# A change to a kernel

A Trainium2 kernel in Tile. Each change is traced through the code before it is run; then its result is given, and at the end why.

## The inputs

From the reference program:

~~~python
D_MODEL = 2048
BATCH = 1
SEQ = 512
DEPTH = 1
CHUNK = 64
D_MIX = D_MODEL
D_HGRN = D_MIX // 2
HGRN_HEAD_DIM = 128
HGRN_HEADS = D_HGRN // HGRN_HEAD_DIM
D_SSM = D_MIX - D_HGRN
SSM_HEAD_DIM = 64
SSM_HEADS = D_SSM // SSM_HEAD_DIM
SSM_GROUPS = 4
SSM_HPG = SSM_HEADS // SSM_GROUPS
SSM_STATE = 128
SSM_CONV = 4
SSM_CONV_DIM = D_SSM + 2 * SSM_GROUPS * SSM_STATE
D_IN_PROJ = 4 * D_HGRN + D_SSM + SSM_CONV_DIM + SSM_HEADS
D_FF = 5632
FFN_CONV = 3
N_MOD = 6
EPS = 1e-6
DT_MIN = 1e-3
DT_MAX = 1e-1
A_MIN = 1.0
A_MAX = 16.0
kernel_name = 'hybrid_hgrn2_ssd_convffn_adaln'
_first_inputs = setup_inputs
_narrow_inputs = setup_inputs
~~~

The reference program's inputs, by name, type and shape:

~~~text
x: float32 [1, 512, 2048]
c: float32 [1, 2048]
w_mod: float32 [1, 2048, 12288]
b_mod: float32 [1, 12288]
norm1_w: float32 [1, 2048]
w_in: float32 [1, 2048, 7184]
hgrn_lb: float32 [2, 1024]
hgrn_gnorm_w: float32 [1, 1024]
ssd_conv_w: float32 [1, 4, 2048]
ssd_conv_b: float32 [1, 2048]
ssd_dt_bias: float32 [1, 16]
ssd_a_log: float32 [1, 16]
ssd_d: float32 [1, 16]
ssd_norm_w: float32 [1, 1024]
w_out: float32 [1, 2048, 2048]
norm2_w: float32 [1, 2048]
ffn_w_up: float32 [1, 2048, 11264]
ffn_conv_w: float32 [1, 3, 11264]
ffn_conv_b: float32 [1, 11264]
ffn_w_down: float32 [1, 5632, 2048]
final_norm_w: float32 [2048]
~~~

## The kernel

This version passes the check below. Parts that the changes do not touch are left out, as marked.

~~~python
from contextlib import ExitStack
import concourse.bass as bass
from concourse import mybir
from concourse._compat import with_exitstack
from concourse.masks import make_identity
F32 = mybir.dt.float32
F32R = mybir.dt.float32r
I8 = mybir.dt.int8
AF = mybir.ActivationFunctionType
ALU = mybir.AluOpType
PSUM = bass.MemoryType.PSUM
P = 128
S = 512
NT = S // P
D = 2048
KT = D // P
DH = 1024
HEADS = 8
GROUPS = 4
HPG = 4
HD = 64
DFF = 5632
NF = DFF // P
EPS = 1e-6
C_Q, C_F, C_V, C_G, C_Z, C_X, C_B, C_C, C_DT = 0, 1024, 2048, 3072, 4096, 5120, 6144, 6656, 7168
SEGMENTS = ((0, 0, 2), (1, 0, 4), (0, 2, 6), (1, 4, 8), (0, 6, 12), (1, 8, 16), (0, 12, 16))
LEVELS = (1, 2, 4, 8, 16, 32, 64)
@with_exitstack
def hybrid_block_kernel(
# ... lines 30 to 34 left out
):
# ... lines 36 to 38 left out
    wmod, win, wout, wup, wdn = w_mod[0], w_in[0], w_out[0], ffn_w_up[0], ffn_w_down[0]
    cst = ctx.enter_context(tc.tile_pool(name="cst", bufs=1))
    big = ctx.enter_context(tc.tile_pool(name="big", bufs=15))
    wst = ctx.enter_context(tc.tile_pool(name="wst", bufs=3))
    modp = ctx.enter_context(tc.tile_pool(name="modp", bufs=3))
    tmp = ctx.enter_context(tc.tile_pool(name="tmp", bufs=10))
    sml = ctx.enter_context(tc.tile_pool(name="sml", bufs=3))
    psa = ctx.enter_context(tc.tile_pool(name="psa", bufs=6, space=PSUM))
    psm = ctx.enter_context(tc.tile_pool(name="psm", bufs=2, space=PSUM))
    uid = [0]
    def nm(s):
        uid[0] += 1
        return f"{s}_{uid[0]}"
    def E(dtype=F32, name="e"):
        return big.tile([P, 2048], dtype, tag="e", name=nm(name))
    def T(name="t", dtype=F32):
        return tmp.tile([P, 512], dtype, tag="t", name=nm(name))
    def ACC(name="acc"):
        return psa.tile([P, 512], F32, tag="acc", name=nm(name))
    def MIS(name="mis"):
        return psm.tile([P, 512], F32, tag="mis", name=nm(name))
    def SM(cols, name="s"):
        return sml.tile([P, cols], F32, tag=f"s{cols}", name=nm(name))
    def CT(shape, name, dtype=F32):
        return cst.tile(shape, dtype, tag=name, name=name)
    V, A, G, PE = nc.vector, nc.scalar, nc.gpsimd, nc.tensor
    def bc(ap, shape):
        return ap.unsqueeze(len(ap.shape)).broadcast_to(shape)
    ident = CT([P, P], "ident")
# ... lines 68 to 74 left out
    V.tensor_copy(out=tri64, in_=tri)
# ... lines 76 to 81 left out
    V.tensor_copy(out=l1m[0:64, 0:64], in_=suf[0:64, 0:64])
    V.tensor_scalar(out=l1m[64:128, 64:128], in0=tri[64:128, 64:128], scalar1=-1.0, scalar2=None, op0=ALU.mult)
# ... lines 84 to 86 left out
    one8 = tmp.tile([P, 256], I8, tag="t", name="one8")
    V.memset(one8, 1)
    for h in LEVELS:
        nb = P // (2 * h)
        m = CT([P, 256], f"lm{h}", I8)
        G.affine_select(out=m, in_=one8, pattern=[[0, 4], [-2 * h, nb], [0, h]], base=0,
                        channel_multiplier=1, compare_op=ALU.is_ge, fill=0.0)
        G.affine_select(out=m, in_=m, pattern=[[0, 4], [2 * h, nb], [0, h]], base=h - 1,
                        channel_multiplier=-1, compare_op=ALU.is_ge, fill=0.0)
        lmask[h] = m
    def vec_t(parts, name):
        rows = T(name + "r")
        n = sum(k for _, k in parts)
        r = 0
        for ap, k in parts:
            nc.scalar.dma_start(out=rows[r:r + k, 0:P], in_=ap)
            r += k
        ps = MIS()
        PE.transpose(out=ps[:, 0:n], in_=rows[0:n, 0:P], identity=ident[0:n, 0:n])
        t = CT([P, n], name)
        V.tensor_copy(out=t, in_=ps[:, 0:n])
        return t
    def r1(ap):
        return ap.rearrange("o (r p) -> (o r) p", p=P)
    def r2(ap):
        return ap.rearrange("o w (r p) -> (o w r) p", p=P)
    cT = vec_t([(r1(c), KT)], "cT")
    csig = SM(KT)
    A.activation(out=csig, in_=cT, func=AF.Sigmoid)
    V.tensor_tensor(out=cT, in0=cT, in1=csig, op=ALU.mult)
    p1 = vec_t([(r1(b_mod), 96), (r1(norm1_w), 16), (r1(norm2_w), 16)], "p1")
    bT, n1T, n2T = p1[:, 0:96], p1[:, 96:112], p1[:, 112:128]
    p2 = vec_t([(r1(hgrn_gnorm_w), 8), (r1(ssd_norm_w), 8), (r2(ssd_conv_w), 64), (r1(ssd_conv_b), 16),
                (hgrn_lb.rearrange("l (r p) -> (l r) p", p=P), 16)], "p2")
    gnT, snT, cwT, cbT = p2[:, 0:8], p2[:, 8:16], p2[:, 16:80], p2[:, 80:96]
    lb0, lb1 = p2[:, 96:104], p2[:, 104:112]
    lmx = SM(8)
    V.tensor_tensor(out=lmx, in0=lb0, in1=lb1, op=ALU.max)
    lbT, omlT = CT([P, 8], "lbT"), CT([P, 8], "omlT")
    le0, le1 = SM(8), SM(8)
    V.tensor_tensor(out=le0, in0=lb0, in1=lmx, op=ALU.subtract)
    V.tensor_tensor(out=le1, in0=lb1, in1=lmx, op=ALU.subtract)
    A.activation(out=le0, in_=le0, func=AF.Exp)
    A.activation(out=le1, in_=le1, func=AF.Exp)
    V.tensor_tensor(out=le1, in0=le1, in1=le0, op=ALU.add)
    V.reciprocal(out=le1, in_=le1)
    V.tensor_tensor(out=lbT, in0=le0, in1=le1, op=ALU.mult)
    V.tensor_scalar(out=omlT, in0=lbT, scalar1=-1.0, scalar2=1.0, op0=ALU.mult, op1=ALU.add)
    dtb = CT([16, 1], "dtb")
    nc.scalar.dma_start(out=dtb, in_=ssd_dt_bias.rearrange("o h -> h o"))
    an = CT([16, 1], "an")
    nc.scalar.dma_start(out=an, in_=ssd_a_log.rearrange("o h -> h o"))
    A.activation(out=an, in_=an, func=AF.Exp)
    V.tensor_scalar(out=an, in0=an, scalar1=-1.0, scalar2=None, op0=ALU.mult)
    dskip = CT([P, 16], "dskip")
    nc.scalar.dma_start(out=dskip, in_=ssd_d[0].partition_broadcast(P))
    def wchunk(dram, k0, nk, pieces):
        raw = wst.tile([P, 2, 512], F32, tag="raw", name=nm("raw"))
        hi = wst.tile([P, 2, 512], F32R, tag="hi", name=nm("whi"), bufs=2)
        lo = wst.tile([P, 2, 512], F32R, tag="lo", name=nm("wlo"), bufs=2)
        o = w = 0
        parts = []
        for c0, n in pieces:
            nc.sync.dma_start(
                out=raw[:, 0:nk, o:o + n],
                in_=dram[k0 * P:(k0 + nk) * P, c0:c0 + n].rearrange("(k p) n -> p k n", p=P))
            if n < P:
                shp = [P, nk, P // n, n]
                parts.append((hi[:, 0:nk, o:o + P].rearrange("p k (r n) -> p k r n", n=n),
                              lo[:, 0:nk, o:o + P].rearrange("p k (r n) -> p k r n", n=n),
                              raw[:, 0:nk, o:o + n].unsqueeze(2).broadcast_to(shp)))
            else:
                w = o + n
            o += n
        if w:
            parts.insert(0, (hi[:, 0:nk, 0:w], lo[:, 0:nk, 0:w], raw[:, 0:nk, 0:w]))
        with tc.high_priority(offset=600):
            for h_, l_, r_ in parts:
                A.copy(out=h_, in_=r_)
                V.tensor_tensor(out=l_, in0=r_, in1=h_.bitcast(F32), op=ALU.subtract)
        return hi, lo
    def mm3(ps, lh, ll, rh, rl, first, last):
        PE.matmul(out=ps, lhsT=lh, rhs=rh, start=first, stop=False)
        PE.matmul(out=ps, lhsT=lh, rhs=rl, start=False, stop=False)
        PE.matmul(out=ps, lhsT=ll, rhs=rh, start=False, stop=last)
    def mod_acc(u):
        acc = modp.tile([P, 512], F32, tag="macc", name=nm("macc"), bufs=2)[:, 0:256]
        for q in range(4):
            m = modp.tile([P, 4, 256], F32, tag="m", name=nm("m"))
            nc.sync.dma_start(out=m, in_=wmod[q * 512:(q + 1) * 512, u * 256:(u + 1) * 256].rearrange(
                "(k p) n -> p k n", p=P))
            for k in range(4):
                kt = 4 * q + k
                if kt == 0:
                    V.tensor_scalar(out=acc, in0=m[:, k, :], scalar1=cT[:, kt:kt + 1], scalar2=None, op0=ALU.mult)
                else:
                    V.scalar_tensor_tensor(out=acc, in0=m[:, k, :], scalar=cT[:, kt:kt + 1], in1=acc,
                                           op0=ALU.mult, op1=ALU.add)
        return acc
    modT = CT([P, 64], "modT")
    MCOL = {0: 0, 1: 16, 3: 32, 4: 48}
    def mod_col(part, j2):
        acc = mod_acc(part * 8 + j2)
        ps = MIS()
        for i in range(2):
            PE.matmul(out=ps[:, i:i + 1], lhsT=acc[:, i * P:(i + 1) * P], rhs=ones[:, 0:1], start=True, stop=True)
        k = 2 * j2
        o = MCOL[part] + k
        V.tensor_tensor(out=modT[:, o:o + 2], in0=ps[:, 0:2], in1=bT[:, part * 16 + k:part * 16 + k + 2], op=ALU.add)
        if part in (1, 4):
            nT = n1T if part == 1 else n2T
            V.scalar_tensor_tensor(out=modT[:, o:o + 2], in0=modT[:, o:o + 2], scalar=1.0, in1=nT[:, k:k + 2],
                                   op0=ALU.add, op1=ALU.mult)
    def mod_pair(j2):
        acc = modp.tile([P, 512], F32, tag="macc", name=nm("macc"), bufs=2)
        for q in range(8):
            m = modp.tile([P, 2, 512], F32, tag="m", name=nm("m"))
            for i, part in enumerate((1, 0)):
                c0 = part * D + j2 * 256
                nc.sync.dma_start(out=m[:, :, i * 256:(i + 1) * 256],
                                  in_=wmod[q * 256:(q + 1) * 256, c0:c0 + 256].rearrange("(k p) n -> p k n", p=P))
            for k in range(2):
                kt = 2 * q + k
                if kt == 0:
                    V.tensor_scalar(out=acc, in0=m[:, k, :], scalar1=cT[:, kt:kt + 1], scalar2=None, op0=ALU.mult)
                else:
                    V.scalar_tensor_tensor(out=acc, in0=m[:, k, :], scalar=cT[:, kt:kt + 1], in1=acc,
                                           op0=ALU.mult, op1=ALU.add)
        ps = MIS()
        for i in range(4):
            PE.matmul(out=ps[:, i:i + 1], lhsT=acc[:, i * P:(i + 1) * P], rhs=ones[:, 0:1], start=True, stop=True)
        k = 2 * j2
        V.tensor_tensor(out=modT[:, 16 + k:18 + k], in0=ps[:, 0:2], in1=bT[:, 16 + k:18 + k], op=ALU.add)
        V.scalar_tensor_tensor(out=modT[:, 16 + k:18 + k], in0=modT[:, 16 + k:18 + k], scalar=1.0,
                               in1=n1T[:, k:k + 2], op0=ALU.add, op1=ALU.mult)
        V.tensor_tensor(out=modT[:, k:k + 2], in0=ps[:, 2:4], in1=bT[:, k:k + 2], op=ALU.add)
    gates = {}
    def gate_tile(part):
        g = modp.tile([P, 2048], F32, tag="gate", name=nm("gate"), bufs=1)
        nc.scalar.dma_start(out=g, in_=b_mod[0, part * D:(part + 1) * D].partition_broadcast(P))
        gates[part] = g
    def mod_row(part, j2):
        acc = mod_acc(part * 8 + j2)
        ps = MIS()
        PE.matmul(out=ps[:, 0:256], lhsT=ones, rhs=acc, start=True, stop=True)
        g = gates[part][:, j2 * 256:(j2 + 1) * 256]
        V.tensor_tensor(out=g, in0=g, in1=ps[:, 0:256], op=ALU.add)
    def rstd_of(ssq, n, width):
        ms = SM(n, "ms")
        V.tensor_scalar(out=ms, in0=ssq, scalar1=1.0 / width, scalar2=EPS, op0=ALU.mult, op1=ALU.add)
        r = SM(n, "rstd")
        G.tensor_tensor(out=r, in0=ms, in1=expo[:, 0:n], op=ALU.pow)
        return r
    def rstd_bcast(rs):
        ps = MIS()
        for t in range(NT):
            PE.matmul(out=ps[:, t * P:(t + 1) * P], lhsT=rs[:, t:t + 1].broadcast_to([P, P]), rhs=ident,
                      start=True, stop=True)
        b = T("rstdb")
        A.copy(out=b, in_=ps)
        return b
    def transposed_one(src, dst, q, t, evac):
        ps = MIS()
        for j in range(4):
            PE.transpose(out=ps[:, j * P:(j + 1) * P], in_=src[:, (4 * q + j) * P:(4 * q + j + 1) * P], identity=ident)
        o = dst.rearrange("p (j s) -> p j s", j=4)[:, :, t * P:(t + 1) * P]
        i = ps.rearrange("p (j s) -> p j s", j=4)
        if evac % 2:
            A.copy(out=o, in_=i)
        else:
            V.tensor_copy(out=o, in_=i)
    def transposed(src_tiles, dst, q, evac):
        for t in range(NT):
            transposed_one(src_tiles[t], dst, q, t, t + evac)
    def modulate(src, kt, rb, a, sh, hi, lo):
        t = T("hm")
        V.scalar_tensor_tensor(out=t, in0=src, scalar=a, in1=rb, op0=ALU.mult, op1=ALU.mult)
        A.activation(out=hi, in_=t, func=AF.Identity, bias=sh)
        V.scalar_tensor_tensor(out=lo, in0=t, scalar=sh, in1=hi.bitcast(F32), op0=ALU.add, op1=ALU.subtract)
    xs_ = []
    for t in range(NT):
        xt = E(name="x")
        nc.sync.dma_start(out=xt, in_=xd[t * P:(t + 1) * P, :])
        xs_.append(xt)
    xT = [E(name="xT") for _ in range(4)]
    for t in range(NT):
        pq = SM(4, "pq")
        for j in range(4):
            junk = T("junk")
            A.activation(out=junk, in_=xs_[t][:, j * 512:(j + 1) * 512], func=AF.Square, accum_out=pq[:, j:j + 1])
        sq = SM(1, "sq")
        V.tensor_reduce(out=sq, in_=pq, op=ALU.add, axis=mybir.AxisListType.X)
        r = rstd_of(sq, 1, D)
        V.tensor_scalar(out=xs_[t], in0=xs_[t], scalar1=r, scalar2=None, op0=ALU.mult)
        for q in range(4):
            transposed_one(xs_[t], xT[q], q, t, q + t)
    hhi = [None] * KT
    hlo = [None] * KT
    htiles = {}
    def h_slot(kt):
        q, j = divmod(kt, 4)
        if j == 0:
            htiles[q] = (E(F32R, "hhi"), E(F32R, "hlo"))
        hi, lo = htiles[q]
        hhi[kt], hlo[kt] = hi[:, j * 512:(j + 1) * 512], lo[:, j * 512:(j + 1) * 512]
    def make_h1(kt):
        h_slot(kt)
        t = T("hm")
        src = xT[kt // 4][:, (kt % 4) * 512:(kt % 4 + 1) * 512]
        A.activation(out=t, in_=src, func=AF.Identity, scale=modT[:, 16 + kt:17 + kt], bias=modT[:, kt:kt + 1])
        A.copy(out=hhi[kt], in_=t)
        V.tensor_tensor(out=hlo[kt], in0=t, in1=hhi[kt].bitcast(F32), op=ALU.subtract)
    def make_h2(kt, src, rb):
        h_slot(kt)
        modulate(src, kt, rb, modT[:, 48 + kt:49 + kt], modT[:, 32 + kt:33 + kt], hhi[kt], hlo[kt])
    ytile = []
    def yv(t):
        return ytile[t // 2].rearrange("p (t f) -> p t f", t=2)[:, t % 2, :]
    xbc = {}
    def ssd_block(ps, g, which):
        ch = {0: 2 * g, 1: 2 * g + 1, 2: 8 + g, 3: 12 + g}[which]
        y = T("cy")
        A.activation(out=y, in_=ps, func=AF.Identity, scale=cwT[:, 48 + ch:49 + ch], bias=cbT[:, ch:ch + 1])
        for k in (1, 2, 3):
            V.scalar_tensor_tensor(out=y[:, k:], in0=ps[:, :S - k], scalar=cwT[:, (3 - k) * 16 + ch:(3 - k) * 16 + ch + 1],
                                   in1=y[:, k:], op0=ALU.mult, op1=ALU.add)
        sg = T("csg")
        A.activation(out=sg, in_=y, func=AF.Sigmoid)
        V.tensor_tensor(out=xbc[g][:, which, :], in0=y, in1=sg, op=ALU.mult)
# ... lines 316 to 318 left out
    e3 = CT([P, 3, 64], "e3")
    def ssd_dt(ps):
        n = 16
        xb, r, e, z, z2, p = (T(s) for s in ("xb", "re", "en", "zz", "z2", "pp"))
        xb, r, e, z, z2, p = (t[0:n, :] for t in (xb, r, e, z, z2, p))
        A.activation(out=xb, in_=ps[0:n, :], func=AF.Identity, bias=dtb)
        V.scalar_tensor_tensor(out=e, in0=xb, scalar=-1.0, in1=xb, op0=ALU.mult, op1=ALU.min)
        A.activation(out=e, in_=e, func=AF.Exp)
        V.tensor_scalar(out=z, in0=e, scalar1=2.0, scalar2=None, op0=ALU.add)
        V.reciprocal(out=z, in_=z)
        V.tensor_tensor(out=z, in0=z, in1=e, op=ALU.mult)
        V.tensor_tensor(out=z2, in0=z, in1=z, op=ALU.mult)
        V.tensor_scalar(out=p, in0=z2, scalar1=1.0 / 19, scalar2=None, op0=ALU.mult)
        for k in (17, 15, 13, 11, 9, 7, 5, 3):
            V.scalar_tensor_tensor(out=p, in0=p, scalar=1.0 / k, in1=z2, op0=ALU.add, op1=ALU.mult)
        V.scalar_tensor_tensor(out=p, in0=p, scalar=1.0, in1=z, op0=ALU.add, op1=ALU.mult)
        V.tensor_scalar(out=r, in0=xb, scalar1=0.0, scalar2=None, op0=ALU.max)
        V.scalar_tensor_tensor(out=r, in0=p, scalar=2.0, in1=r, op0=ALU.mult, op1=ALU.add)
        V.tensor_scalar(out=xb, in0=r, scalar1=an, scalar2=None, op0=ALU.mult)
        pt = MIS()
        for t in range(NT):
            PE.transpose(out=pt[:, t * 16:(t + 1) * 16], in_=r[:, t * P:(t + 1) * P], identity=ident[0:16, 0:16])
            PE.transpose(out=pt[:, 64 + t * 16:64 + (t + 1) * 16], in_=xb[:, t * P:(t + 1) * P], identity=ident[0:16, 0:16])
        V.tensor_copy(out=dtt, in_=pt[:, 0:64])
        V.tensor_copy(out=dta, in_=pt[:, 64:128])
        pc = MIS()
        for i, m in enumerate((tri, suf, ones, tri64, l1m)):
            PE.matmul(out=pc[:, i * 64:(i + 1) * 64], lhsT=m, rhs=dta, start=True, stop=True)
        A.activation(out=e3.rearrange("p a b -> p (a b)"), in_=pc[:, 0:192], func=AF.Exp)
        V.tensor_scalar(out=negb[:, :, :, 0].rearrange("p h c -> p c h"),
                        in0=pc[:, 192:256].rearrange("p (c h) -> p c h", h=16),
                        scalar1=-1.0, scalar2=None, op0=ALU.mult)
        V.tensor_copy(out=negb[:, :, :, 1].rearrange("p h c -> p c h"),
                      in_=pc[:, 256:320].rearrange("p (c h) -> p c h", h=16))
    def ssd_mix(g):
# ... lines 354 to 357 left out
        dt3 = dtt.rearrange("p (c h) -> p c h", h=16)
        hs = slice(4 * g, 4 * g + 4)
        if not ytile:
            ytile.extend([E(name="y"), E(name="y")])
        ea = E(name="xdt")
        xdt = ea[:, 0:1024].rearrange("p (c f) -> p c f", c=4)
        xdec = ea[:, 1024:2048].rearrange("p (c f) -> p c f", c=4)
        bt = T("bt").rearrange("p (c n) -> p c n", c=4)
        cbm = T("cbm").rearrange("p (c t) -> p c t", c=4)
        mt = E(name="mm").rearrange("p (h c t) -> p h c t", h=4, c=4)
        for cp in range(2):
            ps = MIS()
            for cc in range(2):
# ... lines 371 to 385 left out
        ps = MIS()
        for t in range(NT):
            PE.transpose(out=ps[:, t * P:(t + 1) * P], in_=xb[:, 2, t * P:(t + 1) * P], identity=ident)
        A.copy(out=bt, in_=ps.rearrange("p (c f) -> p c f", c=4))
        ps = MIS()
# ... lines 391 to 393 left out
        V.tensor_tensor(out=cbm, in0=ps.rearrange("p (c t) -> p c t", c=4),
                        in1=tri.unsqueeze(1).broadcast_to([P, 4, P]), op=ALU.mult)
        for h in range(4):
            hh = 4 * g + h
            ps = MIS()
            for cch in range(4):
                PE.matmul(out=ps[:, cch * P:(cch + 1) * P],
                          lhsT=dta[:, cch * 16 + hh:cch * 16 + hh + 1].broadcast_to([P, P]), rhs=tri64,
                          start=True, stop=True)
            m = mt[:, h, :, :].rearrange("p c (b t) -> p (c b) t", b=2)
            V.tensor_tensor(out=m, in0=ps.rearrange("p (a t) -> p a t", a=8),
                            in1=bc(negb[:, hh, :, :].rearrange("p c b -> p (c b)"), [P, 8, 64]), op=ALU.add)
            mf = mt[:, h, :, :].rearrange("p c t -> p (c t)")
            V.tensor_scalar(out=mf, in0=mf, scalar1=0.0, scalar2=None, op0=ALU.min)
            A.activation(out=mf, in_=mf, func=AF.Exp)
            V.tensor_tensor(out=mf, in0=mf, in1=cbm.rearrange("p c t -> p (c t)"), op=ALU.mult)
        hprev = None
        for cch in range(4):
            ps = MIS()
            for h in range(4):
                PE.matmul(out=ps[:, h * HD:(h + 1) * HD], lhsT=mt[:, h, cch, :],
                          rhs=xdt[:, cch, h * HD:(h + 1) * HD], start=True, stop=True)
            if cch > 0:
                PE.matmul(out=ps[:, 256:512], lhsT=xb[:, 3, cch * P:(cch + 1) * P], rhs=hprev, start=True, stop=True)
            yo = yv(cch)[:, g * 256:(g + 1) * 256]
            if cch > 0:
# ... lines 420 to 438 left out
    vtiles = {}
    orstd = CT([P, 8, 4], "orstd")
    def ov(t):
        return otile[t // 2].rearrange("p (t f) -> p t f", t=2)[:, t % 2, :]
    def hgrn_f(ps, h):
        f, k = T("F"), T("K")
        A.activation(out=f, in_=ps, func=AF.Sigmoid)
        V.tensor_scalar(out=f, in0=f, scalar1=omlT[:, h:h + 1], scalar2=lbT[:, h:h + 1], op0=ALU.mult, op1=ALU.add)
        A.activation(out=k, in_=ps, func=AF.Sigmoid, scale=-1.0)
        V.tensor_scalar(out=k, in0=k, scalar1=omlT[:, h:h + 1], scalar2=None, op0=ALU.mult)
        return f, k
    def hgrn_q(ps):
        q = T("q")
        A.activation(out=q, in_=ps, func=AF.Sigmoid)
        V.tensor_tensor(out=q, in0=q, in1=ps, op=ALU.mult)
        return q
    def hgrn_mix(h, f, k, q):
        vt = vtiles[h // 4].rearrange("p (c n) -> p c n", c=4)[:, :, (h % 4) * P:(h % 4 + 1) * P]
        att = T("att")
        ps = MIS()
        for cch in range(4):
            sl = slice(cch * P, (cch + 1) * P)
            PE.matmul(out=ps[:, sl], lhsT=k[:, sl], rhs=q[:, sl], start=True, stop=True)
        V.tensor_tensor(out=att.rearrange("p (c t) -> p c t", c=4), in0=ps.rearrange("p (c t) -> p c t", c=4),
                        in1=ident.unsqueeze(1).broadcast_to([P, 4, P]), op=ALU.mult)
        qd = T("Q")
        V.tensor_tensor(out=qd, in0=q, in1=f, op=ALU.mult)
        tt = T("T")
        tcur, toff = f, 0
        for lv in LEVELS:
            nb = S // (2 * lv)
            ps = MIS()
            npc = P // (2 * lv)
# ... lines 472 to 477 left out
            V.copy_predicated(out=av, mask=lmask[lv].rearrange("p (b j) -> p b j", j=lv),
                              data=ps[:, 0:256].rearrange("p (b j) -> p b j", j=lv))
            tv = tcur.rearrange("p (b two) -> p b two", two=2)
            V.tensor_tensor(out=qv[:, :, 1, :], in0=qv[:, :, 1, :], in1=bc(tv[:, :, 0], [P, nb, lv]), op=ALU.mult)
            V.tensor_tensor(out=kv[:, :, 0, :], in0=kv[:, :, 0, :], in1=bc(tv[:, :, 1], [P, nb, lv]), op=ALU.mult)
            tn = tt[:, toff:toff + nb]
            toff += nb
            V.tensor_tensor(out=tn, in0=tv[:, :, 0], in1=tv[:, :, 1], op=ALU.mult)
            tcur = tn
        kt_ = T("Kt")
        ps = MIS()
        for cch in range(4):
            PE.transpose(out=ps[:, cch * P:(cch + 1) * P], in_=k[:, cch * P:(cch + 1) * P], identity=ident)
        A.copy(out=kt_, in_=ps)
        po = MIS()
        st = None
        for cch in range(4):
# ... lines 495 to 509 left out
        for cch in range(4):
# ... lines 511 to 515 left out
        V.tensor_copy(out=orstd[:, h, :], in_=r)
    def feat_group(pieces, blocks, chunk_src=win, kts=range(0, KT, 2), accs=None, span=(0, KT)):
        accs = accs or [ACC() for _ in blocks]
        for k0 in kts:
            hi, lo = wchunk(chunk_src, k0, 2, pieces)
            for kk in range(2):
                kt = k0 + kk
                for a_, b_ in zip(accs, blocks):
                    lh, ll = hi[:, kk, b_], lo[:, kk, b_]
                    mm3(a_, lh, ll, hhi[kt], hlo[kt], kt == span[0], kt == span[1] - 1)
        return accs
    def tok_group(dram, c0, lhi, llo, order):
        accs = [ACC() for _ in range(NT)]
        n = len(order)
        for i in range(0, n, 2):
            hi, lo = wchunk(dram, order[i], 2, [(c0, 512)])
            for kk in range(2):
                kt = order[i] + kk
                for t in range(NT):
                    ts = slice(t * P, (t + 1) * P)
                    mm3(accs[t], lhi[kt][:, ts], llo[kt][:, ts], hi[:, kk, :], lo[:, kk, :],
                        i + kk == 0, i + kk == n - 1)
        return accs
    def bl(i):
        return slice(i * P, (i + 1) * P)
    sets = {
        0: [([(C_X, 256), (C_B, P), (C_C, P)], [(0, 0), (0, 1), (0, 2), (0, 3)]),
            ([(C_X + 256, 256)], [(1, 0), (1, 1)])],
        1: [([(C_X + 512, 256), (C_B + 2 * P, P), (C_C + 2 * P, P)], [(2, 0), (2, 1), (2, 2), (2, 3)]),
            ([(C_B + P, P), (C_C + P, P)], [(1, 2), (1, 3)])],
    }
    for g in range(3):
        xbc[g] = E(name="xbc").rearrange("p (b s) -> p b s", b=4)
    seen = set()
    have = 0
    for st, k0, k1 in SEGMENTS:
        accs = [[ACC() for _ in b] for _, b in sets[st]]
        for ka in range(k0, k1, 2):
            if ka == have:
                mod_pair(ka // 2)
                make_h1(ka)
                make_h1(ka + 1)
                have += 2
            for (pieces, blocks), ac in zip(sets[st], accs):
                feat_group(pieces, [bl(i) for i in range(len(blocks))], kts=[ka], accs=ac, span=(k0, k1))
        for (_, blocks), ac in zip(sets[st], accs):
            for (g, w), a_ in zip(blocks, ac):
                d_ = xbc[g][:, w, :]
                if st not in seen:
                    A.copy(out=d_, in_=a_)
                else:
                    V.tensor_tensor(out=d_, in0=d_, in1=a_, op=ALU.add)
                if k1 == KT:
                    ssd_block(d_, g, w)
        seen.add(st)
    gate_tile(2)
    todo = [(2, j) for j in range(8)] + [(4, j) for j in range(8)] + [(3, j) for j in range(8)]
    def background(n):
        for _ in range(n):
            if todo:
                part, j = todo.pop(0)
                (mod_row if part in (2, 5) else mod_col)(part, j)
    accs = feat_group([(C_DT, 16)], [bl(0)])
    ssd_dt(accs[0])
    accs = feat_group([(C_X + 768, 256), (C_B + 3 * P, P), (C_C + 3 * P, P)], [bl(i) for i in range(4)])
    ssd_mix(0)
    xbc[3] = E(name="xbc").rearrange("p (b s) -> p b s", b=4)
    for i in range(4):
        ssd_block(accs[i], 3, i)
    background(1)
    ssd_mix(1)
    pend = [lambda: ssd_mix(2), lambda: ssd_mix(3)]
    def flush(n=99):
        while pend and n:
            pend.pop(0)()
            n -= 1
    otile.extend([E(name="o"), E(name="o")])
    for grp in range(2):
        accs = tok_group(win, C_V + 512 * grp, hhi, hlo, list(range(KT)))
        vt = E(name="v")
        vtiles[grp] = vt
        for t in range(NT):
            A.copy(out=vt[:, t * 512:(t + 1) * 512], in_=accs[t])
        flush(1)
        background(2)
        for pr in range(2):
            h0 = 4 * grp + 2 * pr
            accs = feat_group([(C_F + P * h0, 256), (C_Q + P * h0, 256)], [bl(i) for i in range(4)])
            fk = [hgrn_f(accs[i], h0 + i) for i in range(2)]
            q = [hgrn_q(accs[2 + i]) for i in range(2)]
            for i in range(2):
                pend.append(lambda h=h0 + i, a=fk[i], b=q[i]: hgrn_mix(h, a[0], a[1], b))
            flush()
            background(2)
    for j in range(2):
        accs = tok_group(win, C_Z + 512 * j, hhi, hlo, list(range(KT)))
        ysq = SM(8, "ysq")
        for t in range(NT):
# ... lines 614 to 622 left out
        for t in range(NT):
            yo = yv(t)[:, j * 512:(j + 1) * 512]
            for i in range(2):
                V.tensor_scalar(out=yo[:, i * 256:(i + 1) * 256], in0=yo[:, i * 256:(i + 1) * 256],
                                scalar1=r[:, 2 * t + i:2 * t + i + 1], scalar2=None, op0=ALU.mult)
        background(2)
    for j in range(2):
        accs = tok_group(win, C_G + 512 * j, hhi, hlo, list(range(KT)))
        for t in range(NT):
            sg = T("gs")
# ... lines 633 to 642 left out
    def make_mix(kt):
        q, j = divmod(kt, 4)
        if q not in mt_:
            mt_[q] = (E(F32R, "mhi"), E(F32R, "mlo"))
        hi, lo = mt_[q][0][:, j * 512:(j + 1) * 512], mt_[q][1][:, j * 512:(j + 1) * 512]
        mhi[kt], mlo[kt] = hi, lo
        src, col, w = (ov, kt, gnT[:, kt:kt + 1]) if kt < 8 else (yv, kt - 8, snT[:, kt - 8:kt - 7])
        ps = MIS()
        for t in range(NT):
            PE.transpose(out=ps[:, t * P:(t + 1) * P], in_=src(t)[:, col * P:(col + 1) * P], identity=ident)
        A.activation(out=hi, in_=ps, func=AF.Copy, scale=w)
        V.scalar_tensor_tensor(out=lo, in0=ps, scalar=w, in1=hi.bitcast(F32), op0=ALU.mult, op1=ALU.subtract)
# ... lines 655 to 662 left out
    x1T = []
    ssq2 = CT([P, 4, 4], "ssq2")
    for q in range(4):
        accs = tok_group(wout, q * 512, mhi, mlo, order)
        cs = slice(q * 512, (q + 1) * 512)
        for t in range(NT):
            m = T("g1")
            V.tensor_tensor(out=m, in0=accs[t], in1=gates[2][:, cs], op=ALU.mult)
            V.tensor_tensor(out=x1[t][:, cs], in0=x1[t][:, cs], in1=m, op=ALU.add)
            A.activation(out=m, in_=x1[t][:, cs], func=AF.Square, accum_out=ssq2[:, t, q:q + 1])
        x1T.append(E(name="x1T"))
        transposed(x1, x1T[q], q, q)
        background(2)
    background(99)
    ssqs = SM(4, "ssq")
    V.tensor_reduce(out=ssqs, in_=ssq2, op=ALU.add, axis=mybir.AxisListType.X)
# ... lines 679 to 685 left out
        rows = T("fr")
        nc.scalar.dma_start(out=rows[0:2 * NF, 0:P], in_=fw[i * 2 * NF:(i + 1) * 2 * NF, :])
        ps = MIS()
        PE.transpose(out=ps[:, 0:2 * NF], in_=rows[0:2 * NF, 0:P], identity=ident[0:2 * NF, 0:2 * NF])
        V.tensor_copy(out=fcw[:, i * 2 * NF:(i + 1) * 2 * NF], in_=ps[:, 0:2 * NF])
    rows = T("fr")
    nc.scalar.dma_start(out=rows[0:2 * NF, 0:P], in_=r1(ffn_conv_b))
    ps = MIS()
    PE.transpose(out=ps[:, 0:2 * NF], in_=rows[0:2 * NF, 0:P], identity=ident[0:2 * NF, 0:2 * NF])
    V.tensor_copy(out=fcb, in_=ps[:, 0:2 * NF])
    gate_tile(5)
    todo.extend((5, j) for j in range(8))
    ahi, alo = [None] * NF, [None] * NF
    def conv3(ps, ch):
        y = T("fy")
        A.activation(out=y, in_=ps, func=AF.Identity, scale=fcw[:, 4 * NF + ch:4 * NF + ch + 1], bias=fcb[:, ch:ch + 1])
        V.scalar_tensor_tensor(out=y[:, 1:], in0=ps[:, :S - 1], scalar=fcw[:, 2 * NF + ch:2 * NF + ch + 1], in1=y[:, 1:],
                               op0=ALU.mult, op1=ALU.add)
        V.scalar_tensor_tensor(out=y[:, 2:], in0=ps[:, :S - 2], scalar=fcw[:, ch:ch + 1], in1=y[:, 2:],
                               op0=ALU.mult, op1=ALU.add)
        return y
    def up(u):
        f0 = 2 * u
        accs = feat_group([(f0 * P, 256), (DFF + f0 * P, 256)], [bl(0), bl(2), bl(1), bl(3)], chunk_src=wup)
        unit = E(F32R, "act")
        for i in range(2):
            f = f0 + i
            yg = conv3(accs[2 * i], f)
            yv_ = conv3(accs[2 * i + 1], NF + f)
            A.activation(out=yg, in_=yg, func=AF.Silu)
            V.tensor_tensor(out=yg, in0=yg, in1=yv_, op=ALU.mult)
            ahi[f], alo[f] = unit[:, i * 512:(i + 1) * 512], unit[:, 1024 + i * 512:1024 + (i + 1) * 512]
            A.copy(out=ahi[f], in_=yg)
            V.tensor_tensor(out=alo[f], in0=yg, in1=ahi[f].bitcast(F32), op=ALU.subtract)
    ssq3 = CT([P, 4, 4], "ssq3")
    def down(p, last):
        for q in range(4):
            accs = tok_group(wdn, q * 512, ahi, alo, list(range(4 * p, 4 * p + 4)))
            cs = slice(q * 512, (q + 1) * 512)
            for t in range(NT):
                m = T("g2")
                V.tensor_tensor(out=m, in0=accs[t], in1=gates[5][:, cs], op=ALU.mult)
                V.tensor_tensor(out=x1[t][:, cs], in0=x1[t][:, cs], in1=m, op=ALU.add)
                if last:
                    A.activation(out=m, in_=x1[t][:, cs], func=AF.Square, accum_out=ssq3[:, t, q:q + 1])
    NP = NF // 4
# ... lines 732 to 746 left out
    V.tensor_reduce(out=ssqs, in_=ssq3, op=ALU.add, axis=mybir.AxisListType.X)
# ... lines 748 to 754 left out
_INS = ['x', 'c', 'w_mod', 'b_mod', 'norm1_w', 'w_in', 'hgrn_lb', 'hgrn_gnorm_w', 'ssd_conv_w', 'ssd_conv_b',
        'ssd_dt_bias', 'ssd_a_log', 'ssd_d', 'ssd_norm_w', 'w_out', 'norm2_w', 'ffn_w_up', 'ffn_conv_w',
        'ffn_conv_b', 'ffn_w_down', 'final_norm_w']
_OUTS = [((1, 512, 2048), 'float32')]
def kernel(**inputs):
# ... lines 760 to 765 left out
    for name in _INS:
        a = _np.ascontiguousarray(inputs[name])
        arrays[f"in_{name}_dram"] = a
        args.append(nc.dram_tensor(f"in_{name}_dram", a.shape, mybir.dt.from_np(a.dtype), kind="ExternalInput").ap())
    for i, (shape, dtype) in enumerate(_OUTS):
        import numpy as np
        args.append(nc.dram_tensor(f"out_{i}_dram", shape, mybir.dt.from_np(np.dtype(dtype)), kind="ExternalOutput").ap())
# ... lines 773 to 777 left out
~~~

## The check

Each version is built for the chip and then run in the instruction-level simulator with its race detector on. The run must end, and the outputs must be finite and agree with the reference within bounds. A version can fail by a data race, a semaphore race, a deadlock, NaN or inf, wrong values, a read of memory that it has not written, or a refusal by the build. The simulator fills memory that was never written with NaN and refuses most reads of bytes that still belong to an earlier tile. Tile gives a tile its slot at its first write; tiles of one tag take their slots in the order in which the code first writes them, while other ready work may be reordered; a deadlock over slots is found when the kernel is built. The race detector takes semaphore waits and drains, with what follows from them, as order. Queue order serves between TensorE's matmuls and transposes, except in the row-tile case below; on another engine it does not order a compute instruction's write after an earlier compute instruction's read, whatever the distance. It also counts as data races, when nothing orders them, two engines on one PSUM bank and 32-partition quadrant, reads included; two matmuls from different row tiles of one tiling mode into one bank and quadrant; and two Pool instructions in which different Q7 cores both read or both write the same 16 partitions, the cores being counted from each operand's start partition. A wait on an engine's compute instruction covers its earlier compute instructions. Most reads of SBUF or PSUM bytes last written under another tensor's name are refused, padding included.

## Change 1, to the kernel above

~~~diff
--- before.py
+++ after.py
@@ -23,7 +23,8 @@
 NF = DFF // P
 EPS = 1e-6
 C_Q, C_F, C_V, C_G, C_Z, C_X, C_B, C_C, C_DT = 0, 1024, 2048, 3072, 4096, 5120, 6144, 6656, 7168
-SEGMENTS = ((0, 0, 2), (1, 0, 4), (0, 2, 6), (1, 4, 8), (0, 6, 12), (1, 8, 16), (0, 12, 16))
+SEGMENTS = ((0, 0, 2), (1, 0, 2), (2, 0, 4), (1, 2, 6), (0, 2, 8), (2, 4, 10), (1, 6, 12), (0, 8, 16), (2, 10, 16),
+            (1, 12, 16))
 LEVELS = (1, 2, 4, 8, 16, 32, 64)
 @with_exitstack
 def hybrid_block_kernel(
@@ -39,8 +40,8 @@
     wmod, win, wout, wup, wdn = w_mod[0], w_in[0], w_out[0], ffn_w_up[0], ffn_w_down[0]
     cst = ctx.enter_context(tc.tile_pool(name="cst", bufs=1))
     big = ctx.enter_context(tc.tile_pool(name="big", bufs=15))
-    wst = ctx.enter_context(tc.tile_pool(name="wst", bufs=3))
-    modp = ctx.enter_context(tc.tile_pool(name="modp", bufs=3))
+    wst = ctx.enter_context(tc.tile_pool(name="wst", bufs=6))
+    modp = ctx.enter_context(tc.tile_pool(name="modp", bufs=2))
     tmp = ctx.enter_context(tc.tile_pool(name="tmp", bufs=10))
     sml = ctx.enter_context(tc.tile_pool(name="sml", bufs=3))
     psa = ctx.enter_context(tc.tile_pool(name="psa", bufs=6, space=PSUM))
@@ -94,12 +95,12 @@
         G.affine_select(out=m, in_=m, pattern=[[0, 4], [2 * h, nb], [0, h]], base=h - 1,
                         channel_multiplier=-1, compare_op=ALU.is_ge, fill=0.0)
         lmask[h] = m
-    def vec_t(parts, name):
+    def vec_t(parts, name, q=nc.gpsimd):
         rows = T(name + "r")
         n = sum(k for _, k in parts)
         r = 0
         for ap, k in parts:
-            nc.scalar.dma_start(out=rows[r:r + k, 0:P], in_=ap)
+            q.dma_start(out=rows[r:r + k, 0:P], in_=ap)
             r += k
         ps = MIS()
         PE.transpose(out=ps[:, 0:n], in_=rows[0:n, 0:P], identity=ident[0:n, 0:n])
@@ -110,36 +111,10 @@
         return ap.rearrange("o (r p) -> (o r) p", p=P)
     def r2(ap):
         return ap.rearrange("o w (r p) -> (o w r) p", p=P)
-    cT = vec_t([(r1(c), KT)], "cT")
+    cT = vec_t([(r1(c), KT)], "cT", nc.scalar)
     csig = SM(KT)
     A.activation(out=csig, in_=cT, func=AF.Sigmoid)
     V.tensor_tensor(out=cT, in0=cT, in1=csig, op=ALU.mult)
-    p1 = vec_t([(r1(b_mod), 96), (r1(norm1_w), 16), (r1(norm2_w), 16)], "p1")
-    bT, n1T, n2T = p1[:, 0:96], p1[:, 96:112], p1[:, 112:128]
-    p2 = vec_t([(r1(hgrn_gnorm_w), 8), (r1(ssd_norm_w), 8), (r2(ssd_conv_w), 64), (r1(ssd_conv_b), 16),
-                (hgrn_lb.rearrange("l (r p) -> (l r) p", p=P), 16)], "p2")
-    gnT, snT, cwT, cbT = p2[:, 0:8], p2[:, 8:16], p2[:, 16:80], p2[:, 80:96]
-    lb0, lb1 = p2[:, 96:104], p2[:, 104:112]
-    lmx = SM(8)
-    V.tensor_tensor(out=lmx, in0=lb0, in1=lb1, op=ALU.max)
-    lbT, omlT = CT([P, 8], "lbT"), CT([P, 8], "omlT")
-    le0, le1 = SM(8), SM(8)
-    V.tensor_tensor(out=le0, in0=lb0, in1=lmx, op=ALU.subtract)
-    V.tensor_tensor(out=le1, in0=lb1, in1=lmx, op=ALU.subtract)
-    A.activation(out=le0, in_=le0, func=AF.Exp)
-    A.activation(out=le1, in_=le1, func=AF.Exp)
-    V.tensor_tensor(out=le1, in0=le1, in1=le0, op=ALU.add)
-    V.reciprocal(out=le1, in_=le1)
-    V.tensor_tensor(out=lbT, in0=le0, in1=le1, op=ALU.mult)
-    V.tensor_scalar(out=omlT, in0=lbT, scalar1=-1.0, scalar2=1.0, op0=ALU.mult, op1=ALU.add)
-    dtb = CT([16, 1], "dtb")
-    nc.scalar.dma_start(out=dtb, in_=ssd_dt_bias.rearrange("o h -> h o"))
-    an = CT([16, 1], "an")
-    nc.scalar.dma_start(out=an, in_=ssd_a_log.rearrange("o h -> h o"))
-    A.activation(out=an, in_=an, func=AF.Exp)
-    V.tensor_scalar(out=an, in0=an, scalar1=-1.0, scalar2=None, op0=ALU.mult)
-    dskip = CT([P, 16], "dskip")
-    nc.scalar.dma_start(out=dskip, in_=ssd_d[0].partition_broadcast(P))
     def wchunk(dram, k0, nk, pieces):
         raw = wst.tile([P, 2, 512], F32, tag="raw", name=nm("raw"))
         hi = wst.tile([P, 2, 512], F32R, tag="hi", name=nm("whi"), bufs=2)
@@ -170,9 +145,9 @@
         PE.matmul(out=ps, lhsT=lh, rhs=rl, start=False, stop=False)
         PE.matmul(out=ps, lhsT=ll, rhs=rh, start=False, stop=last)
     def mod_acc(u):
-        acc = modp.tile([P, 512], F32, tag="macc", name=nm("macc"), bufs=2)[:, 0:256]
+        acc = modp.tile([P, 512], F32, tag="macc", name=nm("macc"))[:, 0:256]
         for q in range(4):
-            m = modp.tile([P, 4, 256], F32, tag="m", name=nm("m"))
+            m = wst.tile([P, 4, 256], F32, tag="raw", name=nm("m"))
             nc.sync.dma_start(out=m, in_=wmod[q * 512:(q + 1) * 512, u * 256:(u + 1) * 256].rearrange(
                 "(k p) n -> p k n", p=P))
             for k in range(4):
@@ -198,9 +173,9 @@
             V.scalar_tensor_tensor(out=modT[:, o:o + 2], in0=modT[:, o:o + 2], scalar=1.0, in1=nT[:, k:k + 2],
                                    op0=ALU.add, op1=ALU.mult)
     def mod_pair(j2):
-        acc = modp.tile([P, 512], F32, tag="macc", name=nm("macc"), bufs=2)
+        acc = modp.tile([P, 512], F32, tag="macc", name=nm("macc"))
         for q in range(8):
-            m = modp.tile([P, 2, 512], F32, tag="m", name=nm("m"))
+            m = wst.tile([P, 2, 512], F32, tag="raw", name=nm("m"))
             for i, part in enumerate((1, 0)):
                 c0 = part * D + j2 * 256
                 nc.sync.dma_start(out=m[:, :, i * 256:(i + 1) * 256],
@@ -212,6 +187,7 @@
                 else:
                     V.scalar_tensor_tensor(out=acc, in0=m[:, k, :], scalar=cT[:, kt:kt + 1], in1=acc,
                                            op0=ALU.mult, op1=ALU.add)
+            yield
         ps = MIS()
         for i in range(4):
             PE.matmul(out=ps[:, i:i + 1], lhsT=acc[:, i * P:(i + 1) * P], rhs=ones[:, 0:1], start=True, stop=True)
@@ -220,6 +196,8 @@
         V.scalar_tensor_tensor(out=modT[:, 16 + k:18 + k], in0=modT[:, 16 + k:18 + k], scalar=1.0,
                                in1=n1T[:, k:k + 2], op0=ALU.add, op1=ALU.mult)
         V.tensor_tensor(out=modT[:, k:k + 2], in0=ps[:, 2:4], in1=bT[:, k:k + 2], op=ALU.add)
+        make_h1(k)
+        make_h1(k + 1)
     gates = {}
     def gate_tile(part):
         g = modp.tile([P, 2048], F32, tag="gate", name=nm("gate"), bufs=1)
@@ -280,6 +258,32 @@
         V.tensor_scalar(out=xs_[t], in0=xs_[t], scalar1=r, scalar2=None, op0=ALU.mult)
         for q in range(4):
             transposed_one(xs_[t], xT[q], q, t, q + t)
+    p1 = vec_t([(r1(b_mod), 96), (r1(norm1_w), 16), (r1(norm2_w), 16)], "p1")
+    bT, n1T, n2T = p1[:, 0:96], p1[:, 96:112], p1[:, 112:128]
+    p2 = vec_t([(r1(hgrn_gnorm_w), 8), (r1(ssd_norm_w), 8), (r2(ssd_conv_w), 64), (r1(ssd_conv_b), 16),
+                (hgrn_lb.rearrange("l (r p) -> (l r) p", p=P), 16)], "p2")
+    gnT, snT, cwT, cbT = p2[:, 0:8], p2[:, 8:16], p2[:, 16:80], p2[:, 80:96]
+    lb0, lb1 = p2[:, 96:104], p2[:, 104:112]
+    lmx = SM(8)
+    V.tensor_tensor(out=lmx, in0=lb0, in1=lb1, op=ALU.max)
+    lbT, omlT = CT([P, 8], "lbT"), CT([P, 8], "omlT")
+    le0, le1 = SM(8), SM(8)
+    V.tensor_tensor(out=le0, in0=lb0, in1=lmx, op=ALU.subtract)
+    V.tensor_tensor(out=le1, in0=lb1, in1=lmx, op=ALU.subtract)
+    A.activation(out=le0, in_=le0, func=AF.Exp)
+    A.activation(out=le1, in_=le1, func=AF.Exp)
+    V.tensor_tensor(out=le1, in0=le1, in1=le0, op=ALU.add)
+    V.reciprocal(out=le1, in_=le1)
+    V.tensor_tensor(out=lbT, in0=le0, in1=le1, op=ALU.mult)
+    V.tensor_scalar(out=omlT, in0=lbT, scalar1=-1.0, scalar2=1.0, op0=ALU.mult, op1=ALU.add)
+    dtb = CT([16, 1], "dtb")
+    nc.gpsimd.dma_start(out=dtb, in_=ssd_dt_bias.rearrange("o h -> h o"))
+    an = CT([16, 1], "an")
+    nc.gpsimd.dma_start(out=an, in_=ssd_a_log.rearrange("o h -> h o"))
+    A.activation(out=an, in_=an, func=AF.Exp)
+    V.tensor_scalar(out=an, in0=an, scalar1=-1.0, scalar2=None, op0=ALU.mult)
+    dskip = CT([P, 16], "dskip")
+    nc.gpsimd.dma_start(out=dskip, in_=ssd_d[0].partition_broadcast(P))
     hhi = [None] * KT
     hlo = [None] * KT
     htiles = {}
@@ -364,7 +368,7 @@
         xdec = ea[:, 1024:2048].rearrange("p (c f) -> p c f", c=4)
         bt = T("bt").rearrange("p (c n) -> p c n", c=4)
         cbm = T("cbm").rearrange("p (c t) -> p c t", c=4)
-        mt = E(name="mm").rearrange("p (h c t) -> p h c t", h=4, c=4)
+        mt = [T("mm").rearrange("p (c t) -> p c t", c=4) for _ in range(4)]
         for cp in range(2):
             ps = MIS()
             for cc in range(2):
@@ -400,10 +404,10 @@
                 PE.matmul(out=ps[:, cch * P:(cch + 1) * P],
                           lhsT=dta[:, cch * 16 + hh:cch * 16 + hh + 1].broadcast_to([P, P]), rhs=tri64,
                           start=True, stop=True)
-            m = mt[:, h, :, :].rearrange("p c (b t) -> p (c b) t", b=2)
+            m = mt[h].rearrange("p c (b t) -> p (c b) t", b=2)
             V.tensor_tensor(out=m, in0=ps.rearrange("p (a t) -> p a t", a=8),
                             in1=bc(negb[:, hh, :, :].rearrange("p c b -> p (c b)"), [P, 8, 64]), op=ALU.add)
-            mf = mt[:, h, :, :].rearrange("p c t -> p (c t)")
+            mf = mt[h].rearrange("p c t -> p (c t)")
             V.tensor_scalar(out=mf, in0=mf, scalar1=0.0, scalar2=None, op0=ALU.min)
             A.activation(out=mf, in_=mf, func=AF.Exp)
             V.tensor_tensor(out=mf, in0=mf, in1=cbm.rearrange("p c t -> p (c t)"), op=ALU.mult)
@@ -411,7 +415,7 @@
         for cch in range(4):
             ps = MIS()
             for h in range(4):
-                PE.matmul(out=ps[:, h * HD:(h + 1) * HD], lhsT=mt[:, h, cch, :],
+                PE.matmul(out=ps[:, h * HD:(h + 1) * HD], lhsT=mt[h][:, cch, :],
                           rhs=xdt[:, cch, h * HD:(h + 1) * HD], start=True, stop=True)
             if cch > 0:
                 PE.matmul(out=ps[:, 256:512], lhsT=xb[:, 3, cch * P:(cch + 1) * P], rhs=hprev, start=True, stop=True)
@@ -543,48 +547,47 @@
             ([(C_X + 256, 256)], [(1, 0), (1, 1)])],
         1: [([(C_X + 512, 256), (C_B + 2 * P, P), (C_C + 2 * P, P)], [(2, 0), (2, 1), (2, 2), (2, 3)]),
             ([(C_B + P, P), (C_C + P, P)], [(1, 2), (1, 3)])],
+        2: [([(C_X + 768, 256), (C_B + 3 * P, P), (C_C + 3 * P, P)], [(3, 0), (3, 1), (3, 2), (3, 3)]),
+            ([(C_DT, 16)], [None])],
     }
-    for g in range(3):
+    for g in range(4):
         xbc[g] = E(name="xbc").rearrange("p (b s) -> p b s", b=4)
+    dtraw = T("dtraw")[0:16, :]
+    steps = [(p, q) for p in range(8) for q in range(9)]
+    gens = [mod_pair(p) for p in range(8)]
+    def advance(p, q=8):
+        while steps and steps[0] <= (p, q):
+            next(gens[steps.pop(0)[0]], None)
     seen = set()
-    have = 0
+    n_piece = 0
     for st, k0, k1 in SEGMENTS:
         accs = [[ACC() for _ in b] for _, b in sets[st]]
         for ka in range(k0, k1, 2):
-            if ka == have:
-                mod_pair(ka // 2)
-                make_h1(ka)
-                make_h1(ka + 1)
-                have += 2
+            advance(ka // 2)
             for (pieces, blocks), ac in zip(sets[st], accs):
                 feat_group(pieces, [bl(i) for i in range(len(blocks))], kts=[ka], accs=ac, span=(k0, k1))
+            n_piece += 1
+            tgt = n_piece * 3
+            advance(*divmod(9 + tgt, 9))
         for (_, blocks), ac in zip(sets[st], accs):
-            for (g, w), a_ in zip(blocks, ac):
-                d_ = xbc[g][:, w, :]
+            for b_, a_ in zip(blocks, ac):
+                src, d_ = (a_[0:16, :], dtraw) if b_ is None else (a_, xbc[b_[0]][:, b_[1], :])
                 if st not in seen:
-                    A.copy(out=d_, in_=a_)
+                    A.copy(out=d_, in_=src)
                 else:
-                    V.tensor_tensor(out=d_, in0=d_, in1=a_, op=ALU.add)
-                if k1 == KT:
-                    ssd_block(d_, g, w)
+                    V.tensor_tensor(out=d_, in0=d_, in1=src, op=ALU.add)
+                if k1 == KT and b_ is not None:
+                    ssd_block(d_, *b_)
+        if k1 == KT and st == 2:
+            ssd_dt(dtraw)
         seen.add(st)
-    gate_tile(2)
     todo = [(2, j) for j in range(8)] + [(4, j) for j in range(8)] + [(3, j) for j in range(8)]
     def background(n):
         for _ in range(n):
             if todo:
                 part, j = todo.pop(0)
                 (mod_row if part in (2, 5) else mod_col)(part, j)
-    accs = feat_group([(C_DT, 16)], [bl(0)])
-    ssd_dt(accs[0])
-    accs = feat_group([(C_X + 768, 256), (C_B + 3 * P, P), (C_C + 3 * P, P)], [bl(i) for i in range(4)])
-    ssd_mix(0)
-    xbc[3] = E(name="xbc").rearrange("p (b s) -> p b s", b=4)
-    for i in range(4):
-        ssd_block(accs[i], 3, i)
-    background(1)
-    ssd_mix(1)
-    pend = [lambda: ssd_mix(2), lambda: ssd_mix(3)]
+    pend = [lambda g=g: ssd_mix(g) for g in (0, 2, 3, 1)]
     def flush(n=99):
         while pend and n:
             pend.pop(0)()
@@ -596,8 +599,10 @@
         vtiles[grp] = vt
         for t in range(NT):
             A.copy(out=vt[:, t * 512:(t + 1) * 512], in_=accs[t])
-        flush(1)
-        background(2)
+        if grp == 0:
+            flush(2)
+        else:
+            background(1)
         for pr in range(2):
             h0 = 4 * grp + 2 * pr
             accs = feat_group([(C_F + P * h0, 256), (C_Q + P * h0, 256)], [bl(i) for i in range(4)])
@@ -606,7 +611,10 @@
             for i in range(2):
                 pend.append(lambda h=h0 + i, a=fk[i], b=q[i]: hgrn_mix(h, a[0], a[1], b))
             flush()
-            background(2)
+            if grp + pr > 0:
+                if not gates:
+                    gate_tile(2)
+                background(2)
     for j in range(2):
         accs = tok_group(win, C_Z + 512 * j, hhi, hlo, list(range(KT)))
         ysq = SM(8, "ysq")
@@ -625,7 +633,7 @@
             for i in range(2):
                 V.tensor_scalar(out=yo[:, i * 256:(i + 1) * 256], in0=yo[:, i * 256:(i + 1) * 256],
                                 scalar1=r[:, 2 * t + i:2 * t + i + 1], scalar2=None, op0=ALU.mult)
-        background(2)
+        background(1)
     for j in range(2):
         accs = tok_group(win, C_G + 512 * j, hhi, hlo, list(range(KT)))
         for t in range(NT):
~~~

### Trace

1. The diff, hunk by hunk.
 - `SEGMENTS` goes from 7 entries over two sets to 10 entries over three.
 - Pools: `wst` default `bufs` 3 to 6 (tag `raw`), `modp` 3 to 2; tag `m` disappears, its tiles now use `raw`.
 - `vec_t` takes a DMA queue; the `p1`, `p2`, `lbT`, `dtb`, `an`, `dskip` block moves after the x loop, onto `nc.gpsimd`.
 - `mod_pair` becomes a generator with `yield` per q, ending in `make_h1` twice.
 - `ssd_mix`: `mt` changes from one `E` tile (tag `e`) to four `T("mm")` tiles (tag `t`).
 - Segment loop: set 2, four `xbc` tiles, `dtraw`, `steps`, `gens`, `advance`, `ssd_dt(dtraw)`.
 - `pend` now holds all four `ssd_mix` calls, order 0, 2, 3, 1. `flush`, `background` and `gate_tile` calls move.

2. Space. `raw` is [P, 2, 512] F32, 4 KiB per partition. Three more slots add 12 KiB; removing the three `m` slots of 4 KiB takes 12 KiB away. `macc` stays at 2 slots, since the new default is 2. `gate` stays at one. `dtraw` and `mm` use existing slots. The sum does not change.

3. Do the moved constants arrive before their readers? `bT` and `n1T` are read in the last part of `mod_pair`, which first runs at `advance(0)`, after the moved block in code. `cwT`, `cbT`, `dtb` and `an` are read in `ssd_block` and `ssd_dt`, later still. `cT` stays early. The new DMAs are plain, with no transpose, and GpSimd may issue those. Tile adds the waits from each tile's accesses.

4. Generator progress. `steps` has nine entries per p. Eight `next` calls reach the eight `yield` lines; the ninth runs the matmuls and `make_h1(k)`, `make_h1(k + 1)`, and the `None` default absorbs the end. First trip: segment (0, 0, 2) has `ka` = 0, `advance(0)` pops (0,0) to (0,8), so `hhi[0]` and `hhi[1]` exist. Afterwards `n_piece` = 1, `tgt` = 3, and `divmod(12, 9)` = (1, 3) advances pair 1 partly. Middle: (2, 4, 10) calls `advance(2)` to `advance(4)`. Last: (1, 12, 16) calls `advance(7)`. Each k is written before its use. `next` on a pair is always in step order, so no generator is skipped.

5. Coverage of the sets. Set 0 has 0-2, 2-8, 8-16; set 1 has 0-2, 2-6, 6-12, 12-16; set 2 has 0-4, 4-10, 10-16. Each covers 16 k tiles once, and `span=(k0, k1)` sets start and stop. `ACC` tiles per segment are 6, 6 and 5 against 6 slots. For `C_DT`, `wchunk` replicates 16 columns eight times, so `a_[0:16, :]` is written; `dtraw` is [16, 512] and `ssd_dt` reads `ps[0:n, :]` with n = 16. Shapes agree.

6. Tag `t` in the segment phase: `dtraw` holds one slot. `ssd_dt` takes six, making seven of 10. This fits.

7. Tag `e`, 15 slots. During the segments, `xT` tiles leave as `make_h1` passes each group of four k, so the eight h tiles and four `xbc` fit. After it: 8 h tiles (read until the `C_G` groups) plus 4 `xbc` = 12. `vt` is written before `flush(2)`, 13. `ssd_mix(0)` then wants `xdt` and two `y` tiles, 16 in all. Can `xbc[0]` be released before the last of these is written? That turns on whether `y` is first written in lines 371 to 385, which are left out. Partly left out: `ssd_mix`. So this suspicion stays possible, not proven.

8. Tag `t`, 10 slots, at the first `flush()` of group 0, pair 0. `flush(2)` has run `ssd_mix(0)` and `ssd_mix(2)`; `pend` still holds `ssd_mix(3)` and `ssd_mix(1)`. Before the flush come `fk = [hgrn_f(accs[i], h0 + i) for i in range(2)]`, which writes `F` and `K` twice (4 slots), and `q = [hgrn_q(...)...]` (2 slots). Their readers are in `hgrn_mix`, appended behind both `ssd_mix` calls. Six slots are therefore held.

9. Then `ssd_mix(3)` asks for `bt`, `cbm` and four `mm`: 6 + 6 = 12 against 10. In the old code it asked only for `bt` and `cbm` from the printed lines, total 8, because `mt` was an `E` tile. Could a slot come free before `mm` number 3 is written? First writes in code order are `bt`, `cbm`, `mm` h = 0, `mm` h = 1, which fills 10. (Any hidden `T` only raises the count.)
 - `cbm` is read by the last multiply of every h, including h = 2 and 3, so it stays.
 - `mm` 0 and 1 are read as `lhsT=mt[h][:, cch, :]` in the chunk loop, whose first `ps` matmuls also need all four h.
 - `bt` holds the transposed B, whose printed lines show its write but not its read. If the read is in the chunk loop, it needs a later `MIS` tile. Only two `MIS` slots exist, and those of h = 2 and h = 3 are both held: the read of each is the add into `m`, which waits for an `mm` slot. Even with `bt` freed, 11 slots would be needed for the other eleven tiles (6 + `cbm` + 4), still above 10.
 - `F`, `K` and `q` are freed only by `hgrn_mix`. Its `att`, `Q` and `T` tiles carry tag `t` and come after `mm` in first-write order, and `qd = q*f` needs such a slot.
 
 So the write of the missing `mm` waits for `hgrn_mix`, which waits behind that write. This cycle is closed by printed lines alone.

10. Remaining places. `gate_tile(2)` under `if not gates` runs at group 0, pair 1, before the first `background` that reaches `mod_row(2, ...)`: `background(2)` follows it in the same branch, and group 1's `background(1)` is later. The `todo` list of 24 is drained by `background(99)`. `mod_acc` now shares `raw` with `wchunk`; each `m` is read by VectorE soon after its load and does not wait on a later `raw` tile. `hgrn_mix` and `kernel` are partly left out, and nothing here rests on their hidden lines.

11. Weighing. The slot cycle on tag `t` is certain on every schedule, since 11 tiles are needed even in the kindest case. The `e` shortage of step 7 comes earlier in the code, is possible, and would be the same kind of failure. Both appear while the kernel is built, before any value is computed. The forecast is a deadlock over slots.

Verdict before the run: it deadlocks (chance of passing: 4 in 100).

### Result

The version deadlocked.

~~~text
DeadlockException: Deadlock detected!
Tile gate_1435_8456 (needed by I-8457, InstDMACopy from kernel.py::204) is waiting for a slot of tag 'gate' of pool 'modp' (bufs=1); all of that tag's slots are held by gate_738_4015.
Tile y_449_2518 (needed by I-2540, InstTensorTensor from kernel.py::384) is waiting for a slot of tag 'e' of pool 'big' (bufs=15); all of that tag's slots are held by hhi_161_799, hhi_234_1227, hhi_308_1663, hhi_88_409, hlo_162_800, hlo_235_1228, hlo_309_1664, hlo_89_410, v_447_2512, xbc_67_349, xbc_68_350, xbc_69_351, xbc_70_352, xdt_450_2519, y_448_2517.
Tile mis_474_2625 (needed by I-2626, InstMatmult from kernel.py::432) is waiting for a slot of tag 'mis' of pool 'psm' (bufs=2); all of that tag's slots are held by mis_458_2534, mis_472_2615.
Tile whi_661_3576 (needed by I-3580, InstTensorCopy from kernel.py::140) is waiting for a slot of tag 'hi' of pool 'wst' (bufs=2); all of that tag's slots are held by whi_655_3514, whi_658_3545.
Tile acc_652_3511 (needed by I-3526, InstMatmult from kernel.py::144) is waiting for a slot of tag 'acc' of pool 'psa' (bufs=6); all of that tag's slots are held by acc_506_2761, acc_507_2762, acc_508_2763, acc_509_2764, acc_650_3509, acc_651_3510.
Tile m_740_4018 (needed by I-4019, InstDMACopy from kernel.py::151) is waiting for a slot of tag 'raw' of pool 'wst' (bufs=6); all of that tag's slots are held by raw_660_3575, raw_663_3606, raw_666_3637, raw_669_3668, raw_672_3699, raw_675_3730.
If the tiles on a line above must be live at the same time, raise bufs= for their tag or give some of them another tag.
  line 781, in kernel: with _tile.TileContext(nc) as tc:
~~~

## Trying a fix

Step 7 found it: 8 h tiles, v_447, four xbc, xdt_450 and y_448 hold tag e's 15 slots; y_449 is the sixteenth. The other lines are waits behind it. Step 9's tag t cycle, unreported, is mended too: ssd_mix(3) and ssd_mix(1) go before F, K and q.

~~~diff
--- before.py
+++ after.py
@@ -596,4 +596,6 @@
     for grp in range(2):
         accs = tok_group(win, C_V + 512 * grp, hhi, hlo, list(range(KT)))
+        if grp == 0:
+            flush(1)
         vt = E(name="v")
         vtiles[grp] = vt
@@ -601,5 +603,5 @@
             A.copy(out=vt[:, t * 512:(t + 1) * 512], in_=accs[t])
         if grp == 0:
-            flush(2)
+            flush(1)
         else:
             background(1)
@@ -607,4 +609,5 @@
             h0 = 4 * grp + 2 * pr
             accs = feat_group([(C_F + P * h0, 256), (C_Q + P * h0, 256)], [bl(i) for i in range(4)])
+            flush()
             fk = [hgrn_f(accs[i], h0 + i) for i in range(2)]
             q = [hgrn_q(accs[2 + i]) for i in range(2)]
~~~

Before v, ssd_mix(0) needs 8 + 4 + 3 = 15 slots of e; with v, ssd_mix(2) needs 8 + 3 + 2 + 1 + 1 = 15. On tag t, bt, cbm and four mm take 6 of 10, without F, K and q. Four accs stay held across two of the flushes, as the old ssd_mix(0) allowed. The risk lies in left-out T tiles, likely at most three live, and in a later hidden fault. A pass is likely. Chance of passing: 88 in 100.

The patched version passed the check.

The run confirms that the patched order builds and passes; it was not run on a chip. The patch cures the shortage within 15 slots and keeps the change. It gives up some freedom of overlap: the accumulators of `v` and of the first `F`, `K` and `q` are held across mixes. The added `flush()` was not tested alone, so the tag `t` cycle stays unproven by a run. The forecast's bound on left-out `T` tiles was a guess.

## Why change 1 failed

The rule that decides is the check's: a tile takes its slot at its first write, tiles of one tag in code order, so the tiles live at once must fit in `bufs`. Before the change the tag fitted exactly: 8 h tiles, 3 `xbc`, 2 `y`, `xdt` and `mm` made 15, because `xbc[3]` and `v` were first written after `ssd_mix(0)`. Moving `mt` to tag `t` saved one slot while two tiles came earlier.

On a chip. The build stops while the instructions are being ordered, so no program exists and nothing reaches a chip.

The trace in hindsight. The main cause given (tag `t`, steps 8 and 9) is not the one reported: the message has no `t` line. Step 7 had the real one but left it "possible, not proven" on left-out lines; the message settles it.

The count of step 9 holds: 11 tiles against 10, even with `bt` freed. No run showed that second fault by itself. The patched version lacks it, since its added `flush()` emits `ssd_mix(3)` and `ssd_mix(1)` before `F`, `K` and `q` are written.

To carry over. When a change allocates tiles earlier or defers their consumers, add up every live tile of the shared tag at each deferred consumer. If the sum exceeds `bufs`, ask whether some holder can still be released before the waiting write; it is a deadlock when every holder is released only by that instruction or by one behind it.
